# A change to a kernel

A Trainium2 kernel in Tile. Each change is traced through the code before it is run; then its result is given, and at the end why.

## The inputs

From the reference program:

~~~python
D_MODEL = 2048
BATCH = 1
SEQ = 512
DEPTH = 1
CHUNK = 64
GDN_HEAD_DIM = 128
GDN_WIDTH = D_MODEL // 2
GDN_HEADS = GDN_WIDTH // GDN_HEAD_DIM
SC_WIDTH = D_MODEL - GDN_WIDTH
GDN_CONV = 4
SC_CONV = 3
FFN_CONV = 3
N_MEM = 256
XATTN_HEADS = 4
XATTN_HEAD_DIM = D_MODEL // XATTN_HEADS
D_FF = ((8 * D_MODEL // 3 + 255) // 256) * 256
N_MIX_IN = 4 * GDN_WIDTH + 2 * GDN_HEADS + 3 * SC_WIDTH
EPS = 1e-6
kernel_name = 'hybrid_gdn_shortconv_memxattn_convffn'
_drawn_inputs = setup_inputs
def setup_inputs(seed: int = 0) -> dict:
    key = jax.random.key(seed)
    ks = jax.random.split(key, 24)
    L, D = DEPTH, D_MODEL
    out_scale = (3 * DEPTH) ** -0.5
    def normal(k, shape, std):
        return jax.random.normal(k, shape, jnp.float32) * std
    def gain(k, shape):
        return 1.0 + normal(k, shape, 0.02)
    dt = jnp.exp(jax.random.uniform(ks[6], (L, GDN_HEADS), jnp.float32,
                                    math.log(1e-3), math.log(1e-1)))
    return {
        'x': normal(ks[0], (BATCH, SEQ, D), 1.0),
        'mem': normal(ks[1], (BATCH, N_MEM, D), 1.0),
        'mix_norm': gain(ks[2], (L, D)),
        'w_mix_in': normal(ks[3], (L, D, N_MIX_IN), D ** -0.5),
        'gdn_conv': normal(ks[4], (L, GDN_CONV, 3 * GDN_WIDTH), GDN_CONV ** -0.5),
        'gdn_a_log': jnp.log(jax.random.uniform(ks[5], (L, GDN_HEADS), jnp.float32, 1.0, 16.0)),
        'gdn_dt_bias': dt + jnp.log(-jnp.expm1(-dt)),
        'gdn_out_norm': gain(ks[7], (L, GDN_HEAD_DIM)),
        'sc_conv': normal(ks[8], (L, SC_CONV, SC_WIDTH), SC_CONV ** -0.5),
        'w_mix_out': normal(ks[9], (L, D, D), D ** -0.5 * out_scale),
        'xattn_norm': gain(ks[10], (L, D)),
        'mem_norm': gain(ks[11], (L, D)),
        'w_xq': normal(ks[12], (L, D, D), D ** -0.5),
        'w_xk': normal(ks[13], (L, D, D), D ** -0.5),
        'w_xv': normal(ks[14], (L, D, D), D ** -0.5),
        'w_xo': normal(ks[15], (L, D, D), D ** -0.5 * out_scale),
        'ffn_norm': gain(ks[16], (L, D)),
        'w_ffn_up': normal(ks[17], (L, D, 2 * D_FF), D ** -0.5),
        'ffn_conv': normal(ks[18], (L, FFN_CONV, 2 * D_FF), FFN_CONV ** -0.5),
        'w_ffn_down': normal(ks[19], (L, D_FF, D), D_FF ** -0.5 * out_scale),
        'final_norm': gain(ks[20], (D,)),
    }
def setup_inputs(seed=0):
    import zlib
    import numpy as np
    out = dict(_drawn_inputs(seed))
    spreads = {}
    factors = {'mix_norm': 3.627,
     'gdn_out_norm': 24.706,
     'xattn_norm': 8.0,
     'mem_norm': 8.0,
     'ffn_norm': 21.286,
     'final_norm': 8.252}
    for name, (base, spread) in spreads.items():
        noise = np.random.default_rng([zlib.crc32(name.encode()), seed]).standard_normal(out[name].shape)
        drawn = base * np.exp(spread * noise) if base else spread * noise
        out[name] = __import__('jax').numpy.asarray(drawn.astype(out[name].dtype))
    for name, factor in factors.items():
        out[name] = (out[name] * factor).astype(out[name].dtype)
    return out
~~~

## The kernel

This version passes the check below. Parts that the changes do not touch are left out, as marked.

~~~python
from contextlib import ExitStack
import numpy as np
import concourse.bass as bass
import concourse.tile as tile
from concourse import mybir
from concourse._compat import with_exitstack
F32 = mybir.dt.float32
F32R = mybir.dt.float32r
AF = mybir.ActivationFunctionType
ALU = mybir.AluOpType
AX = mybir.AxisListType
P = 128
S = 512
D = 2048
KT = D // P
H = 8
# ... lines 17 to 19 left out
DFF = 5632
NF = DFF // P
# ... lines 22 to 26 left out
B = 32
NB = P // B
G = 2
CB = B // G
# ... lines 31 to 38 left out
M_ID, M_U, M_ADDU, M_STRU, M_BLK = range(5)
NMASK = 5
def masks():
# ... lines 42 to 48 left out
    out[:, M_BLK] = row // B == col // B
    return out
def identities():
    out = np.zeros((P // G, G, CB, B), np.float32)
    for c in range(B):
        out[:, c // CB, c % CB, c] = 1.0
    return out.reshape(P, CB * B)
@with_exitstack
def trunk(ctx: ExitStack, tc: tile.TileContext, g):
    nc = tc.nc
    cpool = ctx.enter_context(tc.tile_pool(name="cpool", bufs=1))
    tp = ctx.enter_context(tc.tile_pool(name="tp", bufs=64))
    wp = ctx.enter_context(tc.tile_pool(name="wp", bufs=3))
    sp = ctx.enter_context(tc.tile_pool(name="sp", bufs=2))
    psm = ctx.enter_context(tc.tile_pool(name="psm", bufs=3, space=bass.MemoryType.PSUM))
    psg = ctx.enter_context(tc.tile_pool(name="psg", bufs=5, space=bass.MemoryType.PSUM))
    dpool = ctx.enter_context(tc.tile_pool(name="dpool", bufs=1, space=bass.MemoryType.DRAM))
# ... lines 66 to 68 left out
    nd_d = [dpool.tile([4, 4, NB, B, B], F32, tag=f"nd_d{i}", name=f"nd_d{i}") for i in range(2)]
    xd_d = [dpool.tile([4, 4, NB, B, B], F32, tag=f"xd_d{i}", name=f"xd_d{i}") for i in range(2)]
# ... lines 71 to 73 left out
    y_d = dpool.tile([H, P, S], F32, tag="y_d", name="y_d")
    x2t_d = dpool.tile([4, P, D], F32, tag="x2t_d", name="x2t_d")
    hf_d = dpool.tile([NF // 2, 7, P, S // 2], F32, tag="hf_d", name="hf_d")
    gc_d = dpool.tile([4, H, P], F32, tag="gc_d", name="gc_d")
    uid = [0]
    def nm(s):
        uid[0] += 1
        return f"{s}_{uid[0]}"
    def T(s, dt=F32):
        return tp.tile([P, S], dt, tag="t", name=nm(s))
    def PM(s="pm"):
        return psm.tile([P, S], F32, tag="pm", name=nm(s))
    def PG(s="pg"):
        return psg.tile([P, S], F32, tag="pg", name=nm(s))
    def v4(ap):
        return ap.rearrange("p (j c) -> p j c", j=4)
# ... lines 90 to 102 left out
    def mrep(i):
        return mk[:, i : i + 1, :].broadcast_to([P, 4, P])
# ... lines 105 to 108 left out
    def wpiece(src):
        st = wp.tile([P, 1024], F32, tag="wst", name=nm("wst"), bufs=WST)
# ... lines 111 to 115 left out
        hi = wp.tile([P, 1024], F32R, tag="whi", name=nm("whi"))
        lo = wp.tile([P, 1024], F32R, tag="wlo", name=nm("wlo"))
        nc.scalar.copy(hi, st)
        nc.vector.tensor_tensor(lo, st, f(hi), op=ALU.subtract)
        return hi, lo
    def split(t, s):
        th, tl = T(s + "h", F32R), T(s + "l", F32R)
        nc.scalar.copy(th, t)
        nc.vector.tensor_tensor(tl, t, f(th), op=ALU.subtract)
        return th, tl
    def mm3(ps, wh, wl, xh, xl, first, last):
        nc.tensor.matmul(ps, wh, xh, start=first, stop=False)
        nc.tensor.matmul(ps, wh, xl, start=False, stop=False)
        nc.tensor.matmul(ps, wl, xh, start=False, stop=last)
    def mm2(ps, wh, wl, x, first, last):
        n = x.shape[1] // 2
        nc.tensor.matmul(ps, wh, x, start=first, stop=False, skip_group_check=True)
        nc.tensor.matmul(ps[:, n:], wl, x[:, :n], start=False, stop=last, skip_group_check=True)
    def mm2s(ps, hi, lo, xs, first, last):
        n = xs[0].shape[1] // 2
        for k, x in enumerate(xs):
            nc.tensor.matmul(ps, hi[:, k * P : (k + 1) * P], x, start=first and k == 0, stop=False, skip_group_check=True)
# ... lines 138 to 152 left out
    def weave(chain, wait):
        chains.append([chain, clock[0] + wait, True])
# ... lines 155 to 167 left out
    def piece():
        while order and len(ahead) < 2:
            ahead.append(wpiece(order.pop(0)))
        return ahead.pop(0)
# ... lines 172 to 177 left out
    def rsqrt_begin(ms, ps, scale, bias):
        n = ms.shape[1]
        y, t = (T(s2)[:, :n] if n >= 256 else sp.tile([P, n], F32, tag=f"rs{n}{s2}", name=nm(s2)) for s2 in ("rsy", "rst"))
        nc.scalar.activation(y, ps, AF.Ln, scale=scale, bias=bias)
        nc.scalar.activation(y, y, AF.Exp, scale=-0.5)
# ... lines 183 to 203 left out
    def add_squares(acc, x, first):
        if first:
# ... lines 206 to 215 left out
    def mem_parts(i):
        for k in range(2):
            mw = T("mw", F32R)
            sl = slice(k * NMEM, (k + 1) * NMEM)
            c = col(C_MEMN + 2 * i + k)
            nc.scalar.activation(mw[:, :NMEM], m2s[i][:, sl], AF.Identity, scale=c)
            nc.vector.scalar_tensor_tensor(mw[:, NMEM:], m2s[i][:, sl], c, f(mw)[:, :NMEM], op0=ALU.mult, op1=ALU.subtract)
            mws.append(mw)
    early, eraw = {}, {}
    def early_load(i, q, c0=0, c1=1024):
        if c0 == 0:
            eraw[q, i] = wp.tile([P, 1024], F32, tag="wst", name=nm("wst"), bufs=WST)
# ... lines 228 to 232 left out
    for _ in range(WARM):
        nc.tensor.matmul(v4(warm), onesr, onesr.unsqueeze(1).broadcast_to([P, 4, P]), start=True, stop=True)
    with tc.manual_schedule(engines={mybir.EngineType.Activation, mybir.EngineType.DVE, mybir.EngineType.SP}):
# ... lines 236 to 253 left out
        nc.scalar.activation(na, col(C_ALOG, 8), AF.Exp)
# ... lines 255 to 258 left out
    def mem_cols():
        psr = PG("psrm")
        for mt in range(2):
            for k in range(2):
                c = slice(k * NMEM + mt * P, k * NMEM + (mt + 1) * P)
# ... lines 264 to 275 left out
    def mem_halves(t):
        th = T("kth", F32R)
        nc.scalar.copy(th[:, :NMEM], t)
        nc.vector.tensor_tensor(th[:, NMEM:], t, f(th)[:, :NMEM], op=ALU.subtract)
# ... lines 280 to 282 left out
    def values(w, then, beside):
        srcs = [w[r, i] for r in range(2, KT) for i in range(2)]
        out, sums, halves_ = [], [], []
        ps = [PG("psk") for _ in range(2)]
        for i in range(2):
            for k in range(8):
                for q in range(2):
                    hi, lo = early[q, 2 * i + k // 4]
                    c = slice(k % 4 * P, (k % 4 + 1) * P)
                    mm2(ps[q], hi[:, c], lo[:, c], mws[8 * i + k], i == 0 and k == 0, i == 1 and k == 7)
        sums += ps
        def finish():
            due = halves_.pop(0) if halves_ else None
            if sums:
                halves_.append(mem_sum(sums.pop(0), False))
            if due is not None:
                out.append(mem_halves(due))
        for j in range(len(srcs)):
# ... lines 301 to 311 left out
            mm2s(ps, *ready.pop(0), mws[8 * i : 8 * i + 8], i == 0, i == 1)
            if i == 1:
                sums.append(ps)
        while sums or halves_:
# ... lines 316 to 330 left out
    def mem_squares(i):
        sq = T("sq")
        nc.scalar.activation(sq, m2s[i], AF.Square)
        nc.gpsimd.dma_start(macc, sq, accum_op=ALU.add)
    HK = KT // 2
    S2 = S // 2
    LO, HI = slice(0, S2), slice(S2, S)
    def norm_x(n):
        i = n // 2 + n % 2 * HK
        nc.vector.scalar_tensor_tensor(xts[i], xts[i], col(C_MIXN + i), r0[0], op0=ALU.mult, op1=ALU.mult)
    folds = [(hd, ng, q) for hd in range(XH) for ng in range(4) for q in range(2)]
    fold_w = []
    def fold_pieces(n):
        while len(fold_w) < min(n, len(folds)):
            fold_w.append(wpiece(g["w_xo"][folds[len(fold_w)]]))
    NG = 2 * H
    wba = T("wba").rearrange("p (k n) -> p k n", k=KT)
    nc.vector.memset(wba, 0.0)
    def beside_values(j):
        if j < 6:
            load_x(2 if j else 6)
        elif j == 6:
            nc.sync.dma_start(wba[:, :, 0:NG], g["w_ba"])
        elif j == 20:
            nc.sync.dma_start(mk, g["masks"])
        if 0 < j <= 8:
            squares(2 * j - 2)
# ... lines 358 to 370 stand in the diff
    ident = mk[:, M_ID, :]
    psba = PM("psba")
    def gate_rows(m):
        for n, k in enumerate((2 * m, 2 * m + HK, 2 * m + 1, 2 * m + 1 + HK)):
            nc.tensor.matmul(psba[n * B : (n + 1) * B], wba[:, k], xts[k], start=m == 0, stop=m == 3, skip_group_check=True)
    tt = nc.vector.tensor_tensor
    tbs, uss = [], []
    def open_pool(kept, name, bufs, **more):
        stack = ctx.enter_context(ExitStack())
        kept[:] = [stack, stack.enter_context(tc.tile_pool(name=nm(name), bufs=bufs, **more))]
    def TB(s, dt=F32):
        return tbs[1].tile([P, S], dt, tag="tb", name=nm(s))
    def US(t):
        return uss[1].tile([P, 1024], F32, tag="us", name=nm(t))
    xop = {}
    def operands():
        for r in (1, 2, 3, 4, 5, 6, 7):
            xop[r] = []
    def beside(t):
        o = T("xo", F32R)
        nc.scalar.copy(o[:, LO], t)
        tt(o[:, HI], t, f(o)[:, LO], op=ALU.subtract)
        return o
    def up_prepare(xa, xb):
        xop[1].append(beside(xa[:, LO]))
        xop[2].append(beside(xb[:, LO]))
        xop[3].append(beside(xb[:, HI]))
        tc_, td = TB("tc"), TB("td")
        tt(tc_[:, LO], xa[:, HI], xa[:, LO], op=ALU.subtract)
        tt(tc_[:, HI], xb[:, HI], tc_[:, LO], op=ALU.subtract)
        tt(td[:, LO], xa[:, HI], xb[:, HI], op=ALU.subtract)
        tt(td[:, HI], xb[:, LO], tc_[:, HI], op=ALU.subtract)
        for t, left, right in ((tc_, 5, 6), (td, 7, 4)):
            xop[left].append(beside(t[:, LO]))
            xop[right].append(beside(t[:, HI]))
    def raw(src):
        t = wp.tile([P, 1024], F32, tag="wst", name=nm("wst"), bufs=WST)
        nc.sync.dma_start(t, src)
        return t
    def wsplit(t):
        hi = wp.tile([P, 1024], F32R, tag="whi", name=nm("whi"))
        lo = wp.tile([P, 1024], F32R, tag="wlo", name=nm("wlo"))
        nc.scalar.copy(hi, t)
        tt(lo, t, f(hi), op=ALU.subtract)
        return hi, lo
    def pair_loads(blocks, pos):
        w11, w12, w21, w22 = blocks
        buf = US if pos else lambda t: wp.tile([P, 1024], F32, tag="wst", name=nm(t), bufs=WST)
        s1 = buf("s1")
        if pos == 1:
            nc.gpsimd.dma_start(s1, w21)
        else:
            nc.sync.dma_start(s1, w21)
            nc.gpsimd.dma_start(s1, w22, accum_op=ALU.add)
        a11, a22, a12 = raw(w11), raw(w22), raw(w12)
        if pos == 1:
            return a11, a12, a22, s1, s1
        s3 = buf("s3")
        nc.scalar.activation(s3, a11, AF.Identity, scale=-1.0)
        nc.gpsimd.dma_start(s3, w21, accum_op=ALU.add)
        return a11, a12, a22, s1, s3
    def begin_parts(first):
        a11, a12, a22, s1, s3 = first
        first += [wsplit(a11), wsplit(a12)]
        tt(a11, s1, a11, op=ALU.subtract)
        tt(a12, a12, a11, op=ALU.subtract)
    def begin_products(first):
        px, py = PG("px"), PM("py")
        def some(ps, w, r, low, k0, k1):
            dst, src = (ps[:, HI], LO) if low else (ps, slice(0, S))
            for k in range(k0, k1):
                nc.tensor.matmul(dst, w[low][:, k * P : (k + 1) * P], xop[r][k][:, src], start=low == 0 and k == 0, stop=low == 1 and k == HK - 1, skip_group_check=True)
        bx, by = (px, first[5], 1), (py, first[6], 2)
        for args, low, k0 in ((bx, 0, 0), (bx, 1, 0), (by, 0, 0), (bx, 0, HK - 1), (bx, 1, HK - 1), (by, 1, 0), (by, 0, HK - 1), (by, 1, HK - 1)):
            some(*args, low, k0, HK if k0 else HK - 1)
        first += [px, py]
    def product(ps, w, r, first):
        mm2s(ps, *w, xop[r], first, True)
    def together(t):
        tt(t[:, LO], t[:, LO], t[:, HI], op=ALU.add)
    def quad_left(pos, blocks, first, *between):
        if pos:
            a11, a12, a22, s1, s3 = pair_loads(blocks, pos)
            w1 = wsplit(a11)
            px = PG("px")
            product(px, w1, 1, True)
        else:
            a11, a12, a22, s1, s3, w1, w2, px, py = first
        ga = T("ga")
        nc.scalar.copy(ga, px)
        if pos:
            w2 = wsplit(a12)
            py = PM("py")
            product(py, w2, 2, True)
        between[0]()
        tt(ga, py, ga, op=ALU.add)
        together(ga)
# ... lines 468 to 475 stand in the diff
        else:
            s2 = a11
        product(px, wsplit(s2), 6, False)
        gb = T("gb")
        nc.scalar.copy(gb, px)
        between[2]()
        pz = PG("pz")
        product(pz, wsplit(s1), 5, True)
        ub = T("ub")
# ... lines 485 to 494 stand in the diff
            tt(a12, a12, s2, op=ALU.subtract)
        product(pz, wsplit(a12), 3, False)
        tt(gb, pz, gb, op=ALU.add)
        if whole:
            tt(ga[:, HI], gb[:, LO], gb[:, HI], op=ALU.add)
        else:
            together(gb)
        product(px, wsplit(a22), 4, False)
        ua = T("ua")
        nc.scalar.copy(ua[:, HI], px[:, HI])
        tt(ua[:, LO], px[:, LO], ua[:, HI], op=ALU.add)
        if whole:
            tt(ua[:, HI], ub[:, LO], ub[:, HI], op=ALU.add)
        return ga, gb, ua, ub
    def nothing():
        pass
    quads = []
    for i in range(0, 8, 2):
        quads += [(40 + i, 48 + i, "ch", i), (41 + i, 49 + i, "ch", i + 1), (32 + i, 33 + i, "b", i)]
    for h in range(H):
        quads += [(4 * h, 4 * h + 1, "qk", h), (4 * h + 2, 4 * h + 3, "vz", h)]
    def mix_blocks(pos):
        ta, tb_ = quads[pos][:2]
        return [g["w_mix"][t, q] for t in (ta, tb_) for q in range(2)]
    operands()
    open_pool(tbs, "tb", 8)
    ready_at = (0, 1, 3, 5, 7, 8, 10, 12)
    with tc.manual_schedule(engines={mybir.EngineType.PE}):
        for step in range(4 * XH):
            hd, ng = divmod(step, 4)
            fold_pieces(2 * step + 2)
            if step in (5, 7):
                norm_x(step + 7)
                norm_x(step + 8)
# ... lines 529 to 535 left out
            elif step == 14:
                norm_end(begun, rmem[:, 0])
            if step == 4 * XH - 2:
                fold_pieces(2 * step + 4)
                first = list(pair_loads(mix_blocks(0), 0))
            pss = [PG("psmo") for _ in range(2)]
            for q in range(2):
                hi, lo = fold_w[2 * step + q]
                for mt in range(2):
                    for k in range(2):
# ... lines 546 to 548 left out
                        msl = slice(mt * P, (mt + 1) * P)
                        wsl = slice(k * S, (k + 1) * S)
# ... lines 551 to 553 left out
            if step == 4 * XH - 1:
                begin_parts(first)
            for mt in range(2):
                mt_t = TB("mo")
                nc.scalar.activation(mt_t, pss[mt], AF.Identity, scale=rmc[:, mt : mt + 1])
                nc.scalar.dma_start(mo_d[2 * hd + mt][:, ng * S : (ng + 1) * S], mt_t)
        begin_products(first)
# ... lines 561 to 566 left out
    def gates(ps):
        rows = T("rows")
        nc.scalar.copy(rows, ps)
        yield 0, 1.5
        pst = PG("psbt")
        for j in range(4):
            nc.tensor.transpose(v4(pst)[:, j], v4(rows)[:, j], ident)
        bat = cpool.tile([P, 4, 2 * H], F32, tag="bat", name="bat")
        nc.vector.tensor_reduce(bat, v4(pst).rearrange("p j (q n) -> p j n q", n=B)[:, :, : 2 * H], axis=AX.X, op=ALU.add)
        nc.scalar.activation(beta, bat[:, :, 0:8], AF.Exp, scale=-1.0)
# ... lines 577 to 580 left out
        nc.scalar.activation(tmp1, tmp1, AF.Exp, scale=-1.0)
        nc.scalar.activation(tmp1, tmp1, AF.Ln, bias=1.0)
        nc.vector.scalar_tensor_tensor(gr, gr, 0.0, tmp1, op0=ALU.max, op1=ALU.add)
        nc.vector.scalar_tensor_tensor(gr, gr, -1.0, rep4(na), op0=ALU.mult, op1=ALU.mult)
        yield 0.9, 8.0
# ... lines 586 to 591 left out
        nc.vector.tensor_tensor(kd, gl, gc, op=ALU.subtract)
        nc.scalar.activation(kd, kd, AF.Exp)
        nc.scalar.activation(egl, gl, AF.Exp)
        yield 0.9, 1.5
# ... lines 596 to 600 left out
    def conv(ps, acc, c, taps):
        nc.scalar.activation(acc, ps, AF.Identity, scale=col(c + taps - 1))
        for i in range(1, taps):
            nc.vector.scalar_tensor_tensor(acc[:, i:], ps[:, : S - i], col(c + taps - 1 - i), acc[:, i:], op0=ALU.mult, op1=ALU.add)
    def silu2(src, c):
        acc = T("cv")
        conv(src, acc, c, 4)
        nc.scalar.activation(src, acc, AF.Tanh, scale=0.5)
# ... lines 609 to 613 left out
    def left_tail(kind, i, a, b):
        if kind == "qk":
            keep(0, i, silu2(a, C_GCONV + i * 4))
        elif kind == "vz":
            keep(2, i, silu2(a, C_GCONV + (16 + i) * 4))
        elif kind == "b":
            tt(a, a, sc_y[i], op=ALU.mult)
            nc.scalar.dma_start(ysc_d[i], a)
    def right_tail(kind, i, a, b):
        if kind == "qk":
            keep(1, i, silu2(b, C_GCONV + (8 + i) * 4))
        elif kind == "vz":
            th = T("th")
            nc.scalar.activation(th, b, AF.Tanh, scale=0.5)
            nc.vector.scalar_tensor_tensor(b, th, 1.0, b, op0=ALU.add, op1=ALU.mult)
            keep(3, i, b)
        elif kind == "b":
            tt(b, b, sc_y[i + 1], op=ALU.mult)
            nc.scalar.dma_start(ysc_d[i + 1], b)
        else:
            tt(a, a, b, op=ALU.mult)
            y = sc_y[i] = cpool.tile([P, S], F32, tag="xacc" if i % 2 else "macc", name=nm("ysc"))
            c = C_SCONV + 3 * i
            nc.scalar.activation(y, a, AF.Identity, scale=col(c + 2))
# ... lines 638 to 641 left out
    def run_tails():
        while tails:
            right_tail(*tails.pop())
# ... lines 645 to 654 left out
        for i in range(KT // 4):
            mem_parts(i)
    for pos, (_, _, kind, i) in enumerate(quads):
        if pos == 1:
            tbs[0].close()
            open_pool(uss, "us", 4, reuse_waits="tile")
        last = pos == len(quads) - 1
        left = quad_left(pos, mix_blocks(pos) if pos else None, first, nothing, tails_and_mem if last else run_tails, nothing, some_parts if last else nothing)
        ga, _, ua, _ = quad_right(pos, left, True)
        if last:
            for n in range(KT // 4, KT // 2):
                mem_parts(n)
        left_tail(kind, i, ga, ua)
        tails.append((kind, i, ga, ua))
        if pos > 1:
            next(gate_steps, None)
    run_tails()
    uss[0].close()
    dstack = ctx.enter_context(ExitStack())
    dq = dstack.enter_context(tc.tile_pool(name="dq", bufs=8))
    def DQ(s):
        return dq.tile([P, S], F32, tag="dq", name=nm(s))
    def four(ps, lhs, rhs):
        for n in range(4):
            nc.tensor.matmul(v4(ps)[:, n], v4(lhs)[:, n], v4(rhs)[:, n], start=True, stop=True)
    def turn4(ps, t):
# ... lines 681 to 687 stand in the diff
        return d
    def load_decay(hb, j):
        gb = T("gb")
        nc.sync.dma_start(v4(gb), gc_d[j, 4 * hb : 4 * hb + 4, :].unsqueeze(0).broadcast_to([P, 4, P]))
        return gb
    def prepare_chunk(hb, j):
        i = hb, j
        H4 = slice(4 * hb, 4 * hb + 4)
        gb, k, q = load_decay(hb, j), load4("k", 1, hb, j), load4("q", 0, hb, j)
        yield 0, 9.0
        dt = at[i] = DQ("dt")
        for n in range(4):
            nc.vector.scalar_tensor_tensor(v4(dt)[:, n], v4(gb)[:, n], gc[:, j, 4 * hb + n : 4 * hb + n + 1], mk[:, M_ADDU, :], op0=ALU.subtract, op1=ALU.add)
        nc.scalar.activation(dt, dt, AF.Exp)
        pst, psk = PG("pskt"), PG("pskk")
# ... lines 703 to 709 stand in the diff
        nc.vector.tensor_scalar(ss, ss, 4.0 * EPS, None, op0=ALU.add)
        bk[i] = sp.tile([P, 4], F32, tag="bk", name=nm("bk"), bufs=8)
        nc.vector.reciprocal(bk[i], ss)
        nc.vector.tensor_tensor(bk[i], bk[i], beta[:, j, H4], op=ALU.mult)
# ... lines 714 to 722 stand in the diff
        yield 0, 1.5
        psq = PG("pskq")
# ... lines 725 to 740 stand in the diff
            src = nd_d[hb][:, :, :, i * B // 2 : (i + 1) * B // 2, :].rearrange("j n b r c -> (j n b) (r c)")
            nc.sync.dma_start(t, src.unsqueeze(1).broadcast_to([P // G, G, B * B // 2]))
            ab.append(t.rearrange("p (r c) -> p r c", c=B))
        xb = T("xb")
        nc.sync.dma_start(xb, g["idb"])
        x = xb.rearrange("p (c r) -> p c r", c=CB)
        tm = T("tm")
        yield 0, 10.0, 0
        for m in range(B - 1):
            r, n = B - 1 - m, min(m + 1, CB)
            t = tm[:, : r * n].rearrange("p (c i) -> p c i", c=n)
            am = ab[m // (B // 2)][:, m % (B // 2), m + 1 :].unsqueeze(1).broadcast_to([P, n, r])
            nc.vector.tensor_tensor(t, am, x[:, :n, m : m + 1].broadcast_to([P, n, r]), op=ALU.mult)
            nc.vector.tensor_tensor(x[:, :n, m + 1 :], x[:, :n, m + 1 :], t, op=ALU.subtract)
            if m % 2:
                yield 0, 2.75, 0
        nc.sync.dma_start(xd_d[hb].rearrange("j n b (g c) r -> (j n b g) c r", g=G), x)
        for j in range(4):
            weave(solve(hb, j), 4.0 + 8.0 * j)
        weave(recur(hb), 30.0)
        yield 0, 0, 0
    def solve(hb, j):
        i = hb, j
        v = vv[i] = load4("v", 2, hb, j)
        xd = T("xd")[:, : 4 * B].rearrange("p (j r) -> p j r", j=4)
        nc.sync.dma_start(xd, xd_d[hb][j].rearrange("n b c r -> (b c) n r"))
        yield 0, 5.0, 0
        pt[i] = T("pt")
        p_ = v4(pt[i])
        blk = mk[:, M_BLK, :].rearrange("p (b c) -> p b c", c=B).unsqueeze(1).broadcast_to([P, 4, NB, B])
        nc.vector.tensor_tensor(p_.rearrange("p j (b c) -> p j b c", c=B), xd.unsqueeze(2).broadcast_to([P, 4, NB, B]), blk, op=ALU.mult)
        yield 0, 8.0
        psa = PG("psa")
        turn4(psa, pt[i])
        bt = T("bt")
        nc.scalar.copy(bt, psa)
        psv = PG("psvt")
        turn4(psv, v)
        nc.vector.tensor_tensor(v4(v), v4(psv), bc(nk[i], P), op=ALU.mult)
        yield 1.0, 8.0
        gb, k, q = load_decay(hb, j), load4("k", 1, hb, j), load4("q", 0, hb, j)
        for s in (32, 64):
            pairs = [(slice(2 * a * s, (2 * a + 1) * s), slice((2 * a + 1) * s, (2 * a + 2) * s)) for a in range(P // (2 * s))]
            ps1 = PG("ps1")
            ww = T("ww")
            for ev, od in pairs:
                for n in range(4):
                    nc.tensor.matmul(v4(ps1)[od, n, ev], v4(nt[i])[ev, n, od], v4(bt)[ev, n, ev], start=True, stop=True)
            for ev, od in pairs:
                nc.scalar.copy(v4(ww)[od, :, ev], v4(ps1)[od, :, ev])
            yield 0.5, 4.0
            ps2 = PG("ps2")
            for ev, od in pairs:
                for n in range(4):
                    nc.tensor.matmul(v4(ps2)[ev, n, od], v4(ww)[od, n, ev], p_[od, n, od], start=True, stop=True)
            if s == 32:
                ev, od = pairs[0]
                for n in range(4):
                    nc.tensor.matmul(v4(ps2)[od, n, ev], p_[od, n, od], v4(ww)[od, n, ev], start=True, stop=True)
                nc.vector.tensor_tensor(v4(bt)[od, :, ev], v4(bt)[od, :, ev], v4(ps2)[od, :, ev], op=ALU.subtract)
            for ev, od in pairs:
                nc.vector.tensor_tensor(p_[ev, :, od], p_[ev, :, od], v4(ps2)[ev, :, od], op=ALU.subtract)
            yield (0.7, 4.0) if s == 32 else (0.7, 1.0, 0)
        nc.scalar.activation(gb, gb, AF.Exp)
# ... lines 805 to 807 left out
        solved[i] = True
        yield 0, 0, 0
    def recur(hb):
        st = None
        H4 = slice(4 * hb, 4 * hb + 4)
        for j in range(4):
            i = hb, j
            while i not in solved:
                yield 0, 1.0
            r = vv[i]
            if j:
                pr = PG("pr")
                four(pr, ke[i], st)
                nc.vector.tensor_tensor(r, r, pr, op=ALU.subtract)
                yield 0.9, 4.0
            pv = PG("pv")
            four(pv, pt[i], r)
            vn = T("vn")
            nc.vector.tensor_tensor(v4(vn), v4(pv), bc(bk[i], P), op=ALU.mult)
            if 0 < j < 3:
                sn = T("st")
                nc.vector.tensor_tensor(v4(sn), v4(st), bc(egl[:, j, H4], P), op=ALU.mult)
            yield 0.9, 2.5
            pso = PG("pso")
            for n in range(4):
                if j:
                    nc.tensor.matmul(v4(pso)[:, n], v4(st)[:, n], v4(qd[i])[:, n], start=True, stop=False)
                nc.tensor.matmul(v4(pso)[:, n], v4(vn)[:, n], v4(at[i])[:, n], start=j == 0, stop=True)
            if j < 3:
                pss = PG("pss")
                four(pss, kx[i], vn)
                if j:
                    nc.vector.tensor_tensor(sn, sn, pss, op=ALU.add)
                else:
                    sn = T("st")
                    nc.vector.tensor_copy(sn, pss)
                st = sn
            weave(scaled(hb, j, pso), 2.0)
            yield 2.5, 3.0
    def scaled(hb, j, pso):
        q = qq[hb, j]
        s1, o = T("s1"), T("so")
        nc.scalar.activation(s1, pso, AF.Square)
# ... lines 851 to 857 stand in the diff
        psn = PG("psn")
# ... lines 859 to 877 stand in the diff
        return t
    def out_row(n, xs):
        ps = PM("psx1")
        hi, lo = piece()
        for k in range(8):
            mm3(ps, hi[:, k * P : (k + 1) * P], lo[:, k * P : (k + 1) * P], *xs[k], k == 0, k == 7)
            place(0.69)
        return ps
    kts = []
    for n in range(KT):
        ps = PM("psk")
        for i in range(2):
            hi, lo = piece()
            for k in range(8):
                nc.tensor.matmul(ps, hi[:, k * P : (k + 1) * P], mws[8 * i + k], start=i == 0 and k == 0, stop=False, skip_group_check=True)
                place(0.23)
            for k in range(8):
                nc.tensor.matmul(ps[:, NMEM:], lo[:, k * P : (k + 1) * P], mws[8 * i + k][:, :NMEM], start=False, stop=i == 1 and k == 7, skip_group_check=True)
                place(0.12)
        kts.append(mem_out(ps))
    yp, yl = [], []
    for i in range(KT):
        if 8 <= i < 12:
            yl += [loaded(ysc_d[2 * (i - 8) + n]) for n in range(2)]
        if 9 <= i < 13:
            yp += [split(yl[2 * (i - 9) + n], "yp") for n in range(2)]
        for q in range(2):
            hi, lo = piece()
            ps = PM("pswk")
            for hh in range(2):
                dst = ps[:, hh * NMEM : (hh + 1) * NMEM]
                for k in range(4):
                    c = slice(hh * S + k * P, hh * S + (k + 1) * P)
# ... lines 911 to 918 left out
            nc.scalar.activation(wk, ps, AF.Identity, scale=col(C_XN + i))
# ... lines 920 to 930 left out
    yp = [split(loaded(y_d[h]), "yp") for h in range(H)]
# ... lines 932 to 953 left out
    def turn():
        while probs:
            j, gq, pr = probs.pop(0)
            pt4 = PG("ppt")
            for a in range(4):
                nc.tensor.transpose(v4(pt4)[:, a], v4(pr)[:, a], ident)
            for a in range(4):
                dst = slice(j * P, (j + 1) * P)
                nc.scalar.copy(pth[4 * gq + a][:, dst], v4(pt4)[:, a])
                nc.vector.tensor_tensor(ptl[4 * gq + a][:, dst], v4(pt4)[:, a], f(pth[4 * gq + a])[:, dst], op=ALU.subtract)
    for half in range(2):
        for gq in range(2):
            pss = [(PG if gq else PM)("pss") for _ in range(2)]
            for kp in range(KT // 2):
# ... lines 968 to 970 left out
                for tq in range(2):
                    tsl = slice((2 * half + tq) * P, (2 * half + tq + 1) * P)
                    for k in range(2):
                        kk = 2 * kp + k
                        xh, xl = x1p[kk]
                        wsl = slice(k * S, (k + 1) * S)
# ... lines 977 to 981 left out
            for tq in range(2):
                j = 2 * half + tq
                s3 = pss[tq].rearrange("p (h m) -> p h m", h=2)
                mx = sp.tile([P, 2], F32, tag="mx", name=nm("mx"))
                nc.vector.tensor_reduce(mx, s3, axis=AX.X, op=ALU.max)
# ... lines 987 to 989 left out
                sm = sp.tile([P, 2], F32, tag="sm", name=nm("sm"))
                for hh in range(2):
                    nc.scalar.activation(p3[:, hh], s3[:, hh], AF.Exp, bias=mx[:, hh : hh + 1], scale=rs1[:, j : j + 1], accum_out=sm[:, hh : hh + 1])
# ... lines 993 to 1011 left out
    KD = NF // 2
    up_order = [pos // 2 + pos % 2 * KD for pos in range(NF)]
    def up_blocks(pos):
        i = up_order[pos]
        return [g["w_up"][q] for q in ((i, 0), (i, 1), (NF + i, 0), (NF + i, 1))]
    turned = []
    def turn_rest():
        if turned:
            n, x1 = turned.pop()
            psT = PG("psxt")
            for j in range(4):
                nc.tensor.transpose(v4(psT)[:, j], v4(x1)[:, j], ident)
            x2t = cpool.tile([P, S], F32, tag="macc", name=nm("x2t"))
            nc.scalar.copy(x2t, psT)
            nc.scalar.dma_start(x2t_d[:, :, n * P : (n + 1) * P].rearrange("j p c -> p j c"), v4(x2t))
# ... lines 1027 to 1035 left out
    with tc.manual_schedule(engines={mybir.EngineType.PE}):
# ... lines 1037 to 1039 left out
        for idx in range(KT):
# ... lines 1041 to 1044 left out
            if idx == KT - 2:
                first = list(pair_loads(up_blocks(0), 0))
            if idx > 1:
                out_proj(0)
            turn_rest()
            out_proj(1, idx)
            if idx == KT - 1:
                begin_parts(first)
# ... lines 1053 to 1057 left out
            nc.scalar.activation(xs, x1, AF.Identity, scale=col(C_FFNN + n))
# ... lines 1059 to 1061 left out
        begin_products(first)
    A11, NS2, A12 = 2, 3, 5
    phases = ((0, 2), (2, 4), (4, 6), (6, 7))
    slots = [(ph, k, j) for ph in range(3) for k in range(KD) for j in range(2)] + [(3, k, 0) for k in range(KD)]
    store, sums, pieces, fac, fraw, held = {}, {}, {}, {}, {}, {}
# ... lines 1067 to 1082 left out
    def sum_parts(ts):
        hi = wp.tile([P, 1024], F32R, tag="whi", name=nm("whi"))
        lo = wp.tile([P, 1024], F32R, tag="wlo", name=nm("wlo"))
# ... lines 1086 to 1088 left out
        for i, t in enumerate(ts):
            sl = slice(i * n, (i + 1) * n)
            tt(lo[:, sl], t, f(hi)[:, sl], op=ALU.subtract)
        return hi, lo
    def prepare(i):
        if i >= len(slots) or i in sums:
# ... lines 1095 to 1099 left out
        elif ph == 0:
            t = block(0, 1, k)
            store[k] = halves(US("store")) if k >= KD - 4 else [T("store") for _ in range(2)]
            for dst, x, y in zip(store[k], halves(t), halves(held[0])):
                tt(dst, x, y, op=ALU.subtract)
            ts = store[k]
        elif ph == 1 and j == 0:
            held[0] = block(0, 0, k)
            ts = [held[0]]
        elif ph == 1:
            for dst, y in zip(store[k], halves(held[0])):
                tt(dst, dst, y, op=ALU.subtract)
            ts = store[k]
        elif ph == 2 and j == 0:
            ts = [block(1, 0, k)]
        elif ph == 3 and k % 2 == 0:
# ... lines 1116 to 1123 left out
        sums[i] = ts
    def make(i):
        prepare(i)
        prepare(i + 1)
        if i < len(slots) and i not in pieces:
            pieces[i] = sum_parts(sums.pop(i))
    def add_block():
        if adding:
            k = adding.pop(0)
# ... lines 1133 to 1135 left out
    def unit_conv(u, t):
        cv = T("ucv")
        cc = C_FCONV + 3 * t
        nc.scalar.activation(cv, u, AF.Identity, scale=col(cc + 2))
# ... lines 1140 to 1152 left out
    def up_half(pos, uu, gate):
        i, k = up_order[pos], pos // 2
        cv = unit_conv(uu, NF + i)
        if pos % 2 == 0:
            h1[:] = [cpool.tile([P, S], F32, tag="macc", name=nm("h1"))]
# ... lines 1158 to 1160 left out
        tt(gate, gate, cv, op=ALU.mult)
# ... lines 1162 to 1164 left out
    def unit_sums(pos, gate, n):
        k = pos // 2
        a, b = h1[0], gate
        if n == 0:
            s21 = cpool.tile([P, 2, NMEM], F32, tag="rmem", name=nm("s21"))
            s43 = cpool.tile([P, S], F32, tag="xacc", name=nm("s43"))
            sums4[:] = [s21, s43]
            tt(s21[:, 1], a[:, HI], b[:, HI], op=ALU.add)
            tt(s21[:, 0], a[:, LO], s21[:, 1], op=ALU.subtract)
            return
        s21, s43 = sums4
        tt(s43[:, HI], a[:, HI], a[:, LO], op=ALU.subtract)
        tt(s43[:, LO], b[:, LO], s21[:, 0], op=ALU.add)
        nc.scalar.dma_start(hf_d[k, 3:5].rearrange("f p s -> p f s"), s21)
        nc.scalar.dma_start(hf_d[k, 0:2].rearrange("f p s -> p f s"), s43.rearrange("p (f s) -> p f s", f=2))
        nc.scalar.dma_start(hf_d[k, 5:7].rearrange("f p s -> p f s"), b.rearrange("p (f s) -> p f s", f=2))
    held_up = []
    def run_held():
        if held_up:
            pos, ua, ub, gate = held_up.pop()
            if isinstance(gate, tuple):
                gate = gate_half(up_order[pos], normed(*gate, "ug"))
            up_half(pos, normed(ua, ub, "uu"), gate)
    def first_units():
        for k in range(5):
            fac_load(0, k)
    def norm_rest():
        r2[0] = norm_end(r2[0])
    def norm_rows():
        if not r2:
            r2.append(norm_begin([acc2]))
    for i in range(NF):
# ... lines 1197 to 1203 stand in the diff
            held_up.append((i, ua, ub, gate))
            continue
        a12, a22, s2, s3, px, pz, ga, gb, ub = left
        with tc.manual_schedule(engines={mybir.EngineType.Activation, mybir.EngineType.DVE}):
            product(px, wsplit(s3), 7, False)
            tt(a12, a12, s2, op=ALU.subtract)
            product(pz, wsplit(a12), 3, False)
            w4 = wsplit(a22)
            fac_split(0, 0)
            tt(ub, px, ub, op=ALU.add)
            product(px, w4, 4, False)
            make(0)
            tt(gb, pz, gb, op=ALU.add)
            make(1)
            ua = T("ua")
            nc.scalar.copy(ua, px)
            fac_split(0, 1)
    tail = []
    def gate_sum():
        together(gb)
        tail.append(normed(ga, gb, "ug"))
    def up_sum():
        together(ua)
        together(ub)
        tail.append(normed(ua, ub, "uu"))
    def conv_step(c, a=0):
        if not a:
            cv = T("ucv")
            tail.append(cv)
            nc.scalar.activation(cv, tail[-2], AF.Identity, scale=col(c + 2))
# ... lines 1234 to 1238 left out
    last_i = up_order[NF - 1]
    sums2 = []
    later = [gate_sum, lambda: conv_step(C_FCONV + 3 * last_i), lambda: conv_step(C_FCONV + 3 * last_i, 2), gated, up_sum,
             lambda: conv_step(C_FCONV + 3 * (NF + last_i)), lambda: conv_step(C_FCONV + 3 * (NF + last_i), 2),
             lambda: tt(tail[1], tail[1], tail[3], op=ALU.mult)]
    later += [lambda n=n: unit_sums(NF - 1, tail[1], n) for n in range(2)]
# ... lines 1245 to 1250 left out
    def rows(bs, w, xs, off, first, last, only=None):
        hi, lo = w
        xh, xl = xs
        for b in range(4) if only is None else (only,):
            t, ns = b // 2, b % 2
            c = slice(off + t * P, off + (t + 1) * P)
            n = slice(ns * S, (ns + 1) * S)
            mm3_(bs[b], xh[:, c], xl[:, c], hi[:, n], lo[:, n], first, last)
    def mm3_(ps, xh, xl, wh, wl, first, last):
        nc.tensor.matmul(ps, xh, wh, start=first, stop=False)
# ... lines 1261 to 1264 left out
    def square(dst, ss, m):
        nc.scalar.activation(PG("sq"), dst, AF.Square, accum_out=ss[:, m : m + 1])
    def total(ss, n):
        tot, ms, y = (sp.tile([P, n], F32, tag=f"fa{n}{s2}", name=nm(s2)) for s2 in ("tot", "ms2", "fy"))
        nc.vector.tensor_reduce(tot, ss.rearrange("p (j m) -> p j m", j=n), axis=AX.X, op=ALU.add)
        nc.scalar.activation(y, tot, AF.Sqrt, scale=1.0 / D, bias=cst[:, 0:1])
        nc.vector.tensor_scalar(ms, tot, 1.0 / D, EPS, op0=ALU.mult, op1=ALU.add)
        return ms, y
    def refined(ms, y):
        t = sp.tile([P, ms.shape[1]], F32, tag=f"fa{ms.shape[1]}ft", name=nm("ft"))
# ... lines 1275 to 1279 left out
    def factor(ss, n):
        return refined(*total(ss, n))
# ... lines 1282 to 1285 left out
    with tc.manual_schedule(engines={mybir.EngineType.Activation, mybir.EngineType.DVE, mybir.EngineType.Pool, mybir.EngineType.PE}):
        for i, (ph, k, j) in enumerate(slots):
# ... lines 1288 to 1300 left out
            if later and k > 0:
                later.pop(0)()
# ... lines 1303 to 1306 left out
            rows(bs[j], pieces.pop(i), fac[fkey(ph, k)], (k % 2 if ph == 3 else 1 - j if ph == 2 else j) * S2, k == 0, k == KD - 1)
# ... lines 1308 to 1313 left out
            elif ph == 0:
# ... lines 1315 to 1319 left out
            elif ph == 1 and j == 0:
# ... lines 1321 to 1323 left out
            elif ph == 1:
# ... lines 1325 to 1332 left out
            elif ph == 2 and j == 0:
                for q in range(4):
                    tt(c11[q], c11[q], bs[0][q], op=ALU.add)
            elif ph == 2:
                ss01 = sp.tile([P, 8], F32, tag="ss01", name="ss01")
                ss23 = sp.tile([P, 8], F32, tag="ss23", name="ss23")
# ... lines 1339 to 1362 left out
        def last_scaled(q, r, queue):
            o = T("o")
            nc.scalar.activation(o, u2[q], AF.Identity, scale=r)
# ... lines 1366 to 1385 left out
def kernel(**inputs):
# ... lines 1387 to 1399 left out
    w_mix = tiles(np.concatenate(order, axis=1))
# ... lines 1401 to 1404 left out
    cols = np.concatenate(
        [vec(a["mix_norm"][0]), vec(a["xattn_norm"][0]), vec(a["mem_norm"][0]), vec(a["ffn_norm"][0]), vec(a["final_norm"]),
         taps(a["gdn_conv"][0]), taps(a["sc_conv"][0]), taps(a["ffn_conv"][0]), vec(a["gdn_out_norm"][0]),
         np.broadcast_to(a["gdn_a_log"][0], (P, H)), np.broadcast_to(a["gdn_dt_bias"][0], (P, H))], axis=1)
    arrays = {
# ... lines 1410 to 1422 left out
        "w_dn": np.ascontiguousarray(a["w_ffn_down"][0].reshape(NF, P, 2, 1024).transpose(0, 2, 1, 3)),
# ... lines 1424 to 1433 left out
~~~

## The check

Each version is built for the chip and then run in the instruction-level simulator with its race detector on. The run must end, and the outputs must be finite and agree with the reference within bounds. A version can fail by a data race, a semaphore race, a deadlock, NaN or inf, wrong values, a read of memory that it has not written, or a refusal by the build. The simulator fills memory that was never written with NaN and refuses most reads of bytes that still belong to an earlier tile. Tile gives a tile its slot at its first write; tiles of one tag take their slots in the order in which the code first writes them, while other ready work may be reordered; a deadlock over slots is found when the kernel is built.

## Change 1, to the kernel above

~~~diff
--- before.py
+++ after.py
@@ -358,13 +358,13 @@
             squares(2 * j - 1)
         elif 8 < j < 16:
             mem_squares(j - 8)
-        if j == 10:
+        if j == 12:
             r0.append(norm_begin([xacc]))
-        elif j == 12:
+        elif j == 14:
             r0[0] = norm_end(r0[0])
-        elif j > 12 and j < 25:
-            norm_x(j - 13)
-        elif j == 25:
+        elif 14 < j < 27:
+            norm_x(j - 15)
+        elif j == 27:
             mem_cols()
     with tc.manual_schedule(engines={mybir.EngineType.PE, mybir.EngineType.SP, mybir.EngineType.Activation, mybir.EngineType.DVE}):
         vts = values(g["w_xv"], fold_pieces, beside_values)
@@ -468,8 +468,9 @@
         between[1]()
         if pos == 1:
             s1 = US("s1")
-            tt(s1, s3, a22, op=ALU.add)
-            tt(s3, s3, a11, op=ALU.subtract)
+            with tc.issue_after(behind[0].ins):
+                tt(s1, s3, a22, op=ALU.add)
+                tt(s3, s3, a11, op=ALU.subtract)
         if pos:
             s2 = US("s2")
             tt(s2, s1, a11, op=ALU.subtract)
@@ -485,10 +486,11 @@
         nc.scalar.copy(ub, pz)
         between[3]()
         return a12, a22, s2, s3, px, pz, ga, gb, ub
+    behind = []
     def quad_right(pos, left, whole):
         a12, a22, s2, s3, px, pz, ga, gb, ub = left
         product(px, wsplit(s3), 7, False)
-        tt(ub, px, ub, op=ALU.add)
+        behind[:] = [tt(ub, px, ub, op=ALU.add)]
         if not whole:
             together(ub)
         if pos:
@@ -681,7 +683,7 @@
         for n in range(4):
             nc.tensor.transpose(v4(ps)[:, n], v4(t)[:, n], ident)
     kx, nt, at, bk, nk, pt, vv, ke, qd, qq = ({} for _ in range(10))
-    prepared, solved = [0, 0], {}
+    prepared, solved, sums = [0, 0], {}, {}
     def load4(s2, t, hb, j):
         d = T(s2)
         nc.sync.dma_start(v4(d), qkvz_d[t, 4 * hb : 4 * hb + 4, :, j * P : (j + 1) * P].rearrange("h p c -> p h c"))
@@ -703,7 +705,9 @@
         turn4(pst, k)
         four(psk, k, k)
         yield 1.4, 2.5, 0
-        ss = sp.tile([P, 4], F32, tag="ss", name=nm("ss"), bufs=3)
+        if j == 0:
+            sums[hb] = sp.tile([P, 16], F32, tag="ss", name=nm("ss"))
+        ss = sums[hb][:, 4 * j : 4 * j + 4]
         junk = T("junk")
         for n in range(4):
             nc.scalar.activation(v4(junk)[:, n], v4(pst)[:, n], AF.Square, accum_out=ss[:, n : n + 1])
@@ -714,9 +718,6 @@
         kx[i] = T("kx")
         nc.vector.tensor_tensor(v4(kx[i]), v4(pst), bc(kd[:, j, H4], P), op=ALU.mult)
         yield 0, 1.5, 0
-        nk[i] = sp.tile([P, 4], F32, tag="nk", name=nm("nk"), bufs=8)
-        nc.scalar.activation(nk[i], ss, AF.Ln, scale=0.25)
-        nc.scalar.activation(nk[i], nk[i], AF.Exp, scale=0.5)
         nt[i] = T("nt")
         for n in range(4):
             nc.vector.scalar_tensor_tensor(v4(nt[i])[:, n], v4(psk)[:, n], bk[i][:, n : n + 1], v4(dt)[:, n], op0=ALU.mult, op1=ALU.mult)
@@ -725,16 +726,19 @@
         four(psq, k, q)
         yield 0.9, 1.5, 0
         nc.vector.tensor_tensor(dt, psq, dt, op=ALU.mult)
-        nd = T("nd")
-        nc.vector.tensor_tensor(v4(nd), v4(nt[i]), mrep(M_BLK), op=ALU.mult)
-        ndc = T("ndc")[:, : 4 * B].rearrange("p (j c) -> p j c", j=4)
-        nc.vector.tensor_reduce(ndc, v4(nd).rearrange("p j (b c) -> p j c b", c=B), axis=AX.X, op=ALU.add)
-        nc.sync.dma_start(nd_d[hb][j].rearrange("n b r c -> (b r) n c"), ndc)
+        for b in range(NB):
+            d = slice(b * B, (b + 1) * B)
+            nc.gpsimd.dma_start(nd_d[hb][j][:, b].rearrange("n r c -> r n c"), v4(nt[i])[d, :, d])
         prepared[hb] += 1
         yield 0, 0, 0
     def invert(hb):
         while prepared[hb] < 4:
             yield 0, 1.0, 0
+        n16 = sp.tile([P, 16], F32, tag="nk", name=nm("nk"))
+        nc.scalar.activation(n16, sums[hb], AF.Ln, scale=0.25)
+        nc.scalar.activation(n16, n16, AF.Exp, scale=0.5)
+        for j in range(4):
+            nk[hb, j] = n16[:, 4 * j : 4 * j + 4]
         ab = []
         for i in range(2):
             t = T("ab")
@@ -851,7 +855,6 @@
         nc.scalar.activation(o, pso, AF.Identity, scale=hgain)
         nc.scalar.activation(q, q, AF.Square, scale=0.128)
         nc.gpsimd.tensor_tensor(s1, s1, q, op=ALU.add)
-        z = load4("z", 3, hb, j)
         yield 0, 4.0, 0
         sh, sl = split(s1, "sn")
         yield 0, 6.0
@@ -859,19 +862,27 @@
         nc.tensor.matmul(psn, onesr, sh, start=True, stop=False)
         nc.tensor.matmul(psn, onesr, sl, start=False, stop=True)
         nc.scalar.activation(s1, psn, AF.Ln, bias=cst[:, 1:2], scale=1.0 / P)
-        nc.scalar.activation(s1, s1, AF.Exp, scale=-0.5)
-        yield 0.5, 2.5, 0
-        nc.vector.tensor_tensor(o, o, s1, op=ALU.mult)
-        nc.gpsimd.tensor_tensor(o, o, z, op=ALU.mult)
-        nc.sync.dma_start(y_d[4 * hb : 4 * hb + 4, :, j * P : (j + 1) * P].rearrange("h p c -> p h c"), v4(o))
+        kept[hb, j] = s1, o
+        yield 0.5, 1.0, 0
+        if j % 2 == 0:
+            return
+        for n in (j - 1, j):
+            s1, o = kept.pop((hb, n))
+            z = load4("z", 3, hb, n)
+            nc.scalar.activation(s1, s1, AF.Exp, scale=-0.5)
+            nc.vector.tensor_tensor(o, o, s1, op=ALU.mult)
+            yield 0, 1.2, 0
+            nc.gpsimd.tensor_tensor(o, o, z, op=ALU.mult)
+            nc.gpsimd.dma_start(y_d[4 * hb : 4 * hb + 4, :, n * P : (n + 1) * P].rearrange("h p c -> p h c"), v4(o))
         yield 0, 0
+    kept = {}
     order += [g["w_xk"][n, i] for n in range(KT) for i in range(2)]
     order += [g["w_xq"][i, q] for i in range(KT) for q in range(2)]
     order += [g["w_mo"][n, 1] for n in range(KT)]
     for hb in range(2):
         for j in range(4):
-            weave(prepare_chunk(hb, j), 4.0 + 10.0 * j + hb * 60.0)
-        weave(invert(hb), 20.0 + hb * 65.0)
+            weave(prepare_chunk(hb, j), 4.0 + 10.0 * j + hb * 75.0)
+        weave(invert(hb), 20.0 + hb * 80.0)
     def loaded(src):
         t = T("yg")
         nc.sync.dma_start(t, src)
@@ -1197,7 +1208,7 @@
         if i == 1:
             tbs[0].close()
             open_pool(uss, "us", 4, reuse_waits="tile")
-        left = quad_left(i, up_blocks(i) if i else None, first, norm_rest if i == 1 else turn_rest, run_held, first_units if i == NF - 1 else nothing, norm_rows)
+        left = quad_left(i, up_blocks(i) if i else None, first, norm_rest if i == 1 else turn_rest, nothing if i == 1 else run_held, first_units if i == NF - 1 else nothing, run_held if i == 1 else norm_rows)
         if i < NF - 1:
             ga, gb, ua, ub = quad_right(i, left, False)
             gate = gate_half(up_order[i], normed(ga, gb, "ug")) if i else (ga, gb)
~~~

### Trace

1. Hunks in order.
   - H1 moves `norm_begin([xacc])` to j=12, `norm_end` to 14, `norm_x` to 15..26 and `mem_cols()` to 27.
   - H2 wraps two Vector ops of pos 1 in `tc.issue_after(behind[0].ins)`. H3 fills `behind`.
   - H4 to H6 replace the per-chunk `ss` and `nk` by one `[P, 16]` tile per `hb` (pool sp, two slots). They drop `nd` and `ndc`, and write `nd_d` by four Pool DMAs straight from `nt[i]`.
   - H7 and H8 pair the tails of `scaled` through `kept`, load `z` late, and store `y_d` from Pool. The second head group's start offset goes from 60 to 75, and its `invert` from 65 to 80.
   - H9 moves `run_held` at i=1 from `between[1]` to `between[3]`.

2. H1: does every j exist? `srcs` runs r = 2..15 with i in 0..1, so 28 entries, j = 0..27. `norm_x(j-15)` for j = 15..26 gives n = 0..11, as 13..24 gave before; n = 12..15 come from `norm_x(step + 7)` and `norm_x(step + 8)` at steps 5 and 7. The last `squares` is at j=8 and the last `mem_squares` at j=15, both before their consumers at 12 and 27. The call site of `beside_values` is left out (lines 301 to 311); over the printed range the indices hold.

3. H2 and H3: is `behind` filled before use? `behind = []` executes before any call. Pos 0 takes the `first` branch, then `quad_right(0, ...)` sets `behind[:] = [tt(ub, px, ub, op=ALU.add)]`, and only pos 1 reads it. In the FFN loop i=0 refills it before i=1. The edge goes from an earlier Vector instruction to later ones, so by itself it closes no dependency cycle. Operands of the two wrapped Vector ops are unchanged SBUF tiles.

4. H4 and H5: who writes the bytes of `sums[hb]`? Chunk j writes columns 4j..4j+3: `accum_out=ss[:, n : n + 1]`, then `tensor_scalar(ss, ss, 4.0 * EPS, ...)`. The tile is made when chunk 0 passes its third yield; chunk 1 starts 10.0 later on the same path, so the key exists. `invert` reads all sixteen only after `prepared[hb] < 4` is false, and each chunk increments after its writes. `ss` is not changed after the add, so Ln with scale 0.25 and Exp with 0.5 give the old `nk`. `solve` is woven from the end of `invert`, so `nk[hb, j]` exists for `bc(nk[i], P)`. Two `hb` values fit two slots.

5. Does the name `sums` clash? `values` has its own local. The FFN line `store, sums, pieces, ... = {}, ...` rebinds the same variable of `trunk`, but it stands after the loads of `y_d`, by which point the chains must have run. That closes.

6. H6: the shape. For b=2, `d` is 64..95 and `v4(nt[i])[d, :, d]` is [32, 4, 32]. `nd_d[hb][j][:, 2]` is (n, r, c) = (4, 32, 32), rearranged to (32, 4, 32). Partitions come from dim 0 alone. The old path kept only the diagonal block of each partition and summed the other three as zeros, so the bytes are equal. Four b cover all of `nd_d`, and the sync read in `invert` is of a pool tile, so Tile orders it behind the Pool DMAs. There is no cast and no PSUM operand.

7. H7: does `kept.pop((hb, n))` always find n = j-1? Each `scaled` is woven at 2.0 after its `recur` step, and successive steps are several units apart. Chunk 0 therefore passes `kept[hb, j] = s1, o` before chunk 1 reaches its own. j = 1 pops 0 and 1; j = 3 pops 2 and 3. Arithmetic is the same: Exp of the Ln, times `o`, times `z`. The Pool multiply and the Pool DMA share an issuing queue, but issue order is not completion; the dependency on `o` is a tile dependency that Tile waits on. `y_d` is read later by `loaded(y_d[h])`, again tracked.

8. Slots of tag `t` (64) in that phase: `nd` and `ndc` disappear and `z` arrives late, while an even `s1` and `o` live longer. The second group runs 15 later, so its `kx`, `nt`, `pt`, `vv`, `ke`, `qd`, `qq` (up to 28) meet `kts` (16) and the growing `yp` and `yl` lists more. The weave clock is left out in part, so no total can be formed. A risk stays open here.

9. H9: order of reads first. At i=0, `between[3]` is `norm_rows`, so `r2` gets its begun state. At i=1 `norm_rest` in `between[0]` finishes `r2[0]`. Before the change `norm_rows` at i=1 did nothing because `r2` was non-empty, so losing it costs nothing. `held_up` holds one entry, popped in `between[3]` before i=1 appends its own. Values are right.

10. H9: slots. How many `T` tiles live when `run_held` now starts? `xop` has seven lists of eight `T("xo")`, 56 live until the last unit. That leaves 8. The held unit keeps `ga`, `gb`, `ua`, `ub` of i=0: 4. Formerly, at `between[1]`, only `ga` of i=1 was added: 5. Now `gb` and `ub` are written first (`gb = T("gb")`, `ub = T("ub")`): 7.

11. Is an eighth taken by `r2[0]`? `rsqrt_begin` makes `y, t = (T(s2)[:, :n] if n >= 256 ...)`, so at n = 512 both are tag `t`. `norm_end` takes an optional target elsewhere (`rmem[:, 0]`), but `norm_end(r2[0])` passes none, so the result may well stay in `y`: 8, the pool full. `normed(*gate, "ug")` is named like an allocation; if it takes a new `T`, its first write waits for a slot that `ga` or `gb` of i=0 frees only after that same `normed` reads them. That would be a cycle, found at build. If `normed` works in place, or `r2[0]` sits in another pool, the count is 8 or less and it fits. The bodies of `normed` and `norm_end` are left out, so this is not decided.

12. Weighing. Index, name, shape and data flow checks all close, and no operand is illegal. What can fail is a slot deadlock, first at i=1 of the FFN loop (step 11), second in the woven phase (step 8); both depend on unseen lines. The riskiest new access that closes is the Pool read of `v4(nt[i])[d, :, d]`, closed by the tile dependency into `nd_d` and by `prepared[hb] += 1` after it. The forecast leans slightly to a pass, with a deadlock as the main alternative.

Verdict before the run: it passes the check (chance of passing: 56 in 100).

### Result

The version deadlocked.

~~~text
DeadlockException: Deadlock detected!
Tile ug_2585_14119 (needed by I-14120, InstTensorTensor from kernel.py::1157) is waiting for a slot of tag 't' of pool 'tp' (bufs=64); all of that tag's slots are held by ga_2543_13876, ga_2572_14041, gb_2548_13908, gb_2580_14094, rsy_2555_13937, ua_2563_14005, ub_2552_13931, ub_2584_14117, xo_2338_12953, xo_2339_12956, xo_2340_12959, xo_2343_12968, xo_2344_12971, xo_2345_12974, xo_2346_12977, xo_2365_13074, xo_2366_13077, xo_2367_13080, xo_2370_13089, xo_2371_13092, xo_2372_13095, xo_2373_13098, xo_2392_13195, xo_2393_13198, xo_2394_13201, xo_2397_13210, xo_2398_13213, xo_2399_13216, xo_2400_ [cut]
Tile whi_2627_14380 (needed by I-14382, InstTensorCopy from kernel.py::413) is waiting for a slot of tag 'whi' of pool 'wp' (bufs=3); all of that tag's slots are held by whi_2616_14290, whi_2623_14335, whi_2625_14358.
Tile wst_2666_14607 (needed by I-14608, InstDMACopy from kernel.py::408) is waiting for a slot of tag 'wst' of pool 'wp' (bufs=5); all of that tag's slots are held by wst_2601_14218, wst_2633_14414, wst_2634_14416, wst_2635_14418, wst_2665_14605.
Tile s3_2668_14611 (needed by I-14612, InstActivation from kernel.py::429) is waiting for a slot of tag 'us' of pool 'us_2564' (bufs=4); all of that tag's slots are held by s1_2632_14411, s1_2664_14602, s2_2647_14479, s3_2636_14420.
If the tiles on a line above must be live at the same time, raise bufs= for their tag or give some of them another tag.
  line 1440, in kernel: with tile.TileContext(nc) as tc:
~~~

## Trying a fix

Steps 10 and 11 found this fault, left open there. `ug_2585_14119` waits on tag `t`, bufs=64; the holders, cut after `xo_2400_`, include eight non-`xo` tiles, `rsy_2555_13937`, `gb_2580_14094` and `ub_2584_14117` among them. `run_held` must precede the write of `ub` at i=1.

~~~diff
--- before.py
+++ after.py
@@ -1209,5 +1209,5 @@
             tbs[0].close()
             open_pool(uss, "us", 4, reuse_waits="tile")
-        left = quad_left(i, up_blocks(i) if i else None, first, norm_rest if i == 1 else turn_rest, nothing if i == 1 else run_held, first_units if i == NF - 1 else nothing, run_held if i == 1 else norm_rows)
+        left = quad_left(i, up_blocks(i) if i else None, first, norm_rest if i == 1 else turn_rest, nothing if i == 1 else run_held, run_held if i == 1 else first_units if i == NF - 1 else nothing, norm_rows)
         if i < NF - 1:
             ga, gb, ua, ub = quad_right(i, left, False)
~~~

In `between[2]` the new `ub` is not yet written, so seven tiles stand beside 56 `xo` tiles and `ug` takes slot 64. Its reads then release the old `ga` and `gb`, likely leaving three slots for `ug` and the temporaries of `gate_half`. The held work still runs later than in `between[1]`, as the change intended. A third temporary in left-out code, or a fault hidden by the deadlock, is the main risk; a pass is more likely. Chance of passing: 83 in 100.

The patched version passed the check.

The run confirms that `ug` and what follows fit in 64 slots; it does not show the temporaries of `gate_half`, at whose left-out lines the forecast guessed, and the patched version was not run on a chip. "must precede the write of `ub`" is too strong: another tag or more slots could also break the wait. The patch cures the fault and gives up the `between[3]` placement. The other hunks were not tested alone.

## Why change 1 failed

The rule that decides the case is Tile's: a first write waits until its tag has a free slot. A consumer that allocates from the tag it would free therefore needs a slot beforehand. In the kernel before the change, `run_held` in `between[1]` at i=1 met the four held tiles, the new `ga` and the norm factor. Beside the 56 `xo` tiles, that left two slots.

On a chip. The build stops while the instructions are being ordered, so no program exists and nothing reaches a chip.

The trace in hindsight. Steps 11 and 12 weighed the case wrongly. Step 11 reached the full pool, then left the matter at "If `normed` works in place, or `r2[0]` sits in another pool, the count is 8 or less and it fits", and step 12 leaned to a pass on that chance. Printed code pointed the other way: `normed(*gate, "ug")` passes a name string, as the calls of `T` do, and `rsqrt_begin` takes tag `t` for `n >= 256`, so a 512-wide factor occupies a slot. The message bears out both readings. A margin falling from two free slots to none should have outweighed an unsupported in-place reading.

Step 8's second risk, slots in the woven phase, does not appear in the message. The patched version keeps that tile usage and passed the check. Step 4 says that the `sums[hb]` tile is made after chunk 0's third yield; the printed code has only two before it, `yield 0, 9.0` and `yield 1.4, 2.5, 0`. Step 1 labels the ten hunks of the diff as nine, so its labels from H6 on do not match the diff's hunks. Neither slip affects the outcome.

To carry over. When a callback that both consumes held tiles and allocates from their tag is moved later, count that tag's live tiles at the new call point, including long-lived operands and norm factors. Require that its first new tile can get a slot before the callback releases any old one: one that is free, or one that work not waiting on the callback will free.
